# A change to a kernel

A Trainium2 kernel in Tile for eight cores. Each change is traced through the code before it is run; then its result is given, and at the end why.

## The inputs

From the reference program:

~~~python
D_MODEL = 2048
BATCH = 1
SEQ = 256
DEPTH = 2
CHUNK = 64
EPS = 1e-6
M_HEADS = 8
M_DV = D_MODEL // 2 // M_HEADS
M_DK = M_DV // 2
M_CONV = 4
G_HEADS = 4
G_DV = D_MODEL // 2 // G_HEADS
G_DK = G_DV // 2
G_RANK = 16
G_TAU = 16.0
S5_GROUP = 16
S5_GROUPS = D_MODEL // S5_GROUP
S5_STATE = 64
D_FF = ((8 * D_MODEL) // 3 + 127) // 128 * 128
FFN_CONV = 3
M_QK = M_HEADS * M_DK
M_V = M_HEADS * M_DV
G_QK = G_HEADS * G_DK
G_V = G_HEADS * G_DV
SPLITS = (M_QK, M_QK, M_V, M_V, M_HEADS, M_HEADS, G_QK, G_QK, G_V, G_V, G_RANK)
SPLIT_IDX = tuple(np.cumsum(SPLITS)[:-1].tolist())
IN_WIDTH = sum(SPLITS)
MIX_WIDTH = M_V + G_V
N_EVEN = (DEPTH + 1) // 2
N_ODD = DEPTH // 2
kernel_name = "hybrid_mlstm_gla_s5_streaming_encoder"
~~~

The reference program's inputs, by name, type and shape, before any split over the cores:

~~~text
x: bfloat16 [1, 256, 2048]
norm_mix: bfloat16 [2, 2048]
norm_ffn: bfloat16 [2, 2048]
ffn_w_up: bfloat16 [2, 2048, 11008]
ffn_conv_w: bfloat16 [2, 3, 11008]
ffn_conv_b: bfloat16 [2, 11008]
ffn_w_down: bfloat16 [2, 5504, 2048]
norm_final: bfloat16 [2048]
w_in: bfloat16 [1, 2048, 6176]
m_conv_w: bfloat16 [1, 4, 1024]
m_conv_b: bfloat16 [1, 1024]
m_b_igate: bfloat16 [1, 8]
m_b_fgate: bfloat16 [1, 8]
m_head_norm: bfloat16 [1, 1024]
g_w_gate: bfloat16 [1, 16, 512]
g_b_gate: bfloat16 [1, 512]
g_head_norm: bfloat16 [1, 1024]
w_out: bfloat16 [1, 2048, 2048]
s5_lambda_re: bfloat16 [1, 128, 64]
s5_lambda_im: bfloat16 [1, 128, 64]
s5_log_dt: bfloat16 [1, 128]
s5_b_re: bfloat16 [1, 128, 64, 16]
s5_b_im: bfloat16 [1, 128, 64, 16]
s5_c_re: bfloat16 [1, 128, 16, 64]
s5_c_im: bfloat16 [1, 128, 16, 64]
s5_d: bfloat16 [1, 2048]
s5_w_glu: bfloat16 [1, 2048, 2048]
s5_b_glu: bfloat16 [1, 2048]
~~~

## The kernel

This version passes the check below. Parts that the changes do not touch are left out, as marked.

~~~python
import contextlib
import itertools
import math
import ml_dtypes
import numpy as np
from concourse import mybir
import concourse.bass as bass
ALL = ("core_a", "core_b", "hbm")
GROUPS = [list(range(8))]
BF = mybir.dt.bfloat16
F32 = mybir.dt.float32
ALU = mybir.AluOpType
ACT = mybir.ActivationFunctionType
EPS = 1e-6
FW = 688
TWO_PI = 2.0 * math.pi
MAGIC = 1.5 * 2.0 ** 23
SIN_SCALE = 6.283185
ALIAS = {"es1": "an", "es2": "an2", "fin0": "u0"}
LNEXP = "natural_log_exp_and_others"
SILU = "silu_and_others"
GELU = "gelu_apprx_tanh_and_others"
# ... lines 23 to 42 left out
    same = blk[:, None] == blk[None, :]
# ... lines 44 to 53 left out
        for hd in range(2):
# ... lines 55 to 57 left out
OFFB = dict(ident=0, bd16=128, diag=256, inter=384)
OFF = dict(ident=0, neg=128, c64=256, tau=320)
NCONST = 325
def kernel(tc, ins, outs):
# ... lines 62 to 71 left out
    with es:
        wp = es.enter_context(tc.sbuf_pool(name="wp", bufs=1))
        sp = es.enter_context(tc.sbuf_pool(name="sp", bufs=1))
        tp = es.enter_context(tc.sbuf_pool(name="tp", bufs=3))
        pp = es.enter_context(tc.psum_pool(name="pp", bufs=1))
        class Ov:
            def __init__(self, pool):
                self.pool, self.pos, self.at = pool, {}, {}
            def __call__(self, chain, shape, dt, name):
                n = int(np.prod(shape[1:])) * (2 if dt == BF else 4)
                key = ALIAS.get(name, name)
                if key not in self.at:
                    self.at[key] = self.pos.get(chain, 0)
                    self.pos[chain] = self.at[key] + (n + 63) // 64 * 64
                return self.pool.tile(shape, dt, name=name, offset=self.at[key], tag="%s_%s" % (chain, name))
        ov1 = Ov(es.enter_context(tc.sbuf_pool(name="ov1", bufs=1)))
        ov2 = Ov(es.enter_context(tc.sbuf_pool(name="ov2", bufs=1)))
        def ps(shape, dt=F32, ring="b"):
            return pp.tile(shape, dt, name="p" + ring, tag="p" + ring, bufs=5 if ring == "a" else 3)
        V, S, G, T, Q = nc.vector, nc.scalar, nc.gpsimd, nc.tensor, nc.sync
        onesb = sp.tile([128, 128], BF, name="onesb")
        V.memset(onesb[:], 1.0)
        onesf = sp.tile([128, 128], F32, name="onesf")
# ... lines 95 to 99 left out
        cth = sp.tile([128, 512], BF, name="cth")
        S.dma_start(out=cth[:], in_=k_half[:, :])
        pr0 = sp.tile([16, 128], BF, name="pr0")
        S.dma_start(out=pr0[:], in_=ins["norm_mix"][0].rearrange("(a b) -> a b", b=128))
        ct = sp.tile([128, NCONST], F32, name="ct")
        S.preload_act_table_set(LNEXP)
        def cst(n, w):
            return ct[:, OFF[n]:OFF[n] + w]
        def csth(n):
            return cth[:, OFFB[n]:OFFB[n] + 128]
        identb = csth("ident")
        lamr8 = sp.tile([8, 3, 128], BF, name="lamr8")
        ld8 = sp.tile([8, 2], BF, name="ld8")
        braw = ov2("P", [128, 2, 8, 16], BF, "braw")
        cl = ov2("P", [128, 2, 2, 64], BF, "cl")
        pr1 = sp.tile([128, 128], BF, name="pr1")
        pr = sp.tile([128, 128], BF, name="pr")
        pr2 = sp.tile([128, 128], BF, name="pr2")
# ... lines 118 to 122 left out
        bif = sp.tile([8, 2], BF, name="bif")
# ... lines 124 to 127 left out
        gwg = sp.tile([16, 128], BF, name="gwg")
# ... lines 129 to 132 left out
        PN = dict(nf0=0, nf1=2, nm1=4, nfin=6, d=8, bglu=10)
# ... lines 134 to 153 left out
        wbig = wp.tile([128, 12288], BF, name="wbig")
        wqk = wbig[:, 0:4096].rearrange("p (k f) -> p k f", f=256)
        wvo = wbig[:, 4096:12288].rearrange("p (k f) -> p k f", f=512)
        wex = sp.tile([128, 16, 16], BF, name="wex")
        win = ins["w_in"]
        xown = ov1("M", [128, 2, 256], BF, "xown")
        KC = 4
# ... lines 161 to 170 left out
        wo = wp.tile([128, 16, 256], BF, name="wo", tag="wo")
        Q.dma_start(out=wo[:], in_=ins["w_out"][0].rearrange("(k p) f -> p k f", p=128))
        def cpar(l, kk, kind, i, q=slice(0, 128)):
            if kind == 2:
                c = 80 + l * 3 + kk if kk < 3 else 86 + l
            else:
                c = kind * 40 + ((l * 3 + kk) * 5 if kk < 3 else 30 + l * 5) + i
            return pc2[q, c:c + 1]
        W0_ = ins["ffn_w_up"]
        wA = wp.tile([128, 16, 512], BF, name="wA")
        wB = wp.tile([128, 16, 512], BF, name="wB")
        wC = wp.tile([128, 16, 384], BF, name="wC")
        G.memset(wC[:, :, 176:192], 0.0)
        G.memset(wC[:, :, 240:256], 0.0)
        def load_up(l, which, part=slice(None)):
            pieces = {"A": ((wA, 0, 0, 256), (wA, 256, 5504, 256)),
                      "B": ((wB, 0, 256, 256), (wB, 256, 5760, 256)),
                      "C": ((wC, 0, 512, 176), (wC, 256, 5504 + 512, 128), (wC, 192, 5504 + 640, 48))}[which][part]
            for (dst, o, c, w) in pieces:
                Q.dma_start(out=dst[:, :, o:o + w], in_=W0_[l, :, bass.ds(pid * FW + c, w)].rearrange("(k p) f -> p k f", p=128))
        load_up(0, "A")
        load_up(0, "B", slice(0, 1))
        Ez = sp.tile([128, 2, 4, 8, 2, 16], BF, name="Ez")
        Fz = sp.tile([128, 2, 5, 8, 2, 16], BF, name="Fz")
        G.memset(Ez[:], 0.0)
        G.memset(Fz[:], 0.0)
        epst = sp.tile([128, 1], F32, name="epst")
        V.memset(epst[:], EPS)
        halfpi = sp.tile([128, 1], F32, name="halfpi")
        V.memset(halfpi[:], math.pi / 2)
        def columns(name, rows):
            c = sp.tile([128, 128], F32, name=name)
            t_ = ps([128, 128], BF)
            T.transpose(t_[:], rows[:], identb)
            V.tensor_copy(c[:], t_[:])
            return c
        pc1 = sp.tile([128, 128], F32, name="pc1")
        rs0 = sp.tile([128, 2], F32, name="rs0")
        ss0 = sp.tile([128, 2, 2], F32, name="ss0")
        pc0 = sp.tile([128, 16], F32, name="pc0")
        mix = [sp.tile([128, 256], BF, name="mix%d" % j) for j in range(2)]
        h = [sp.tile([128, 256], F32, name="h%d" % j) for j in range(2)]
# ... lines 213 to 216 left out
        sg = ov1("M", [128, 2, 256], F32, "sg")
        def P(n, i=0):
            if n in PN1:
                return pc1[:, PN1[n] + i:PN1[n] + i + 1]
            return pc[:, PN[n] + i:PN[n] + i + 1]
        def rstd_from(dst, src, n, p=128):
            S.activation(dst, src, ACT.Ln, bias=epst[0:p, :], scale=1.0 / n)
            S.activation(dst, dst, ACT.Exp, scale=-0.5)
        def pin(ins):
            tc.keep_in_program_order(ins)
# ... lines 227 to 255 left out
        def params():
            t_ = ps([128, 128], BF)
            T.transpose(t_[:], pr1[:], identb)
            V.tensor_copy(pc1[:], t_[:])
        clb = ov2("P", [128, 4, 2, 64], BF, "clb")
        def residual():
            V.tensor_copy(lamr8[:, 2, :].rearrange("p (h n) -> p h n", h=2), ld8[:].unsqueeze(2).broadcast_to([8, 2, 64]))
            V.tensor_copy(clb[:], cl[:].rearrange("p r d n -> p (r d) n").unsqueeze(2).broadcast_to([128, 4, 2, 64]))
            t_ = ps([128, 2, 256], BF)
            for j in range(2):
                for tt in range(2):
                    T.transpose(t_[:, j, tt * 128:(tt + 1) * 128], xown[:, tt, j * 128:(j + 1) * 128], identb)
            for j in range(2):
                S.copy(h[j][:], t_[:, j])
        def project(hook):
            front()
            pq, pk, pe = ps([128, 256], F32, "a"), ps([128, 256], F32, "a"), ps([16, 256], F32, "a")
            pvo = [ps([128, 512], F32, "a") for _ in range(2)]
            res = dict(q=pq, k=pk, e=pe, vo=pvo)
            def qk_part(k):
                f = dict(start=(k == 0), stop=(k == 15))
                T.matmul(pq[:], lhsT=wqk[:, k, 0:128], rhs=uT[:, k], **f)
                T.matmul(pk[:], lhsT=wqk[:, k, 128:256], rhs=uT[:, k], **f)
            def vo_part(k):
                for tt in range(2):
                    T.matmul(pvo[tt][:], lhsT=uT[:, k, tt * 128:(tt + 1) * 128], rhs=wvo[:, k], start=(k == 0), stop=(k == 15))
            for c in range(4):
                if c == 3:
                    hook("mid", res)
                if c < 3:
                    for k in range(c * 4, c * 4 + 4):
# ... lines 287 to 289 left out
                if c == 0:
                    prb = ps([128, 256])
                    for tt in range(2):
                        T.matmul(prb[:, tt * 128:(tt + 1) * 128], lhsT=onesf[:], rhs=rsd[:, tt], start=True, stop=True)
                    V.tensor_copy(rbx[:], prb[:])
                    for k in range(16):
                        T.matmul(pe[:], lhsT=wex[:, k], rhs=uT[:, k], start=(k == 0), stop=(k == 15))
                    hook("ext", res)
                elif c == 3:
                    for k in range(12, 14):
                        vo_part(k)
                    hook("qk", res)
                    for k in range(14, 16):
                        vo_part(k)
                    hook("vo", res)
        def logsig(dst, z, t1, t2):
            V.scalar_tensor_tensor(t1, z, -1.0, z, op0=ALU.mult, op1=ALU.min)
            S.activation(t2, t1, ACT.Exp)
            S.activation(t2, t2, ACT.Ln, bias=1.0)
            V.scalar_tensor_tensor(dst, z, 0.0, t2, op0=ALU.min, op1=ALU.subtract)
        def table(name):
            tc.keep_in_program_order(S.preload_act_table_set(name))
        def finish(ytok, norm):
            t_ = ps([128, 2, 256], BF)
            for j in range(2):
                for tt in range(2):
                    T.transpose(t_[:, j, tt * 128:(tt + 1) * 128], ytok[:, tt, j * 128:(j + 1) * 128], identb)
            for j in range(2):
                lm = V.tensor_scalar(mix[j][:], t_[:, j], P(norm, j), None, op0=ALU.mult)
            with tc.issue_after(lm.ins):
                residual()
        mark = ov1.pos["M"]
        with tc.If(pid < 4) as cmp:
            dg = ov1("M", [128, 2, 4, 128], BF, "dg")
            qkp = ov1("M", [128, 2, 259], BF, "qkp")
            V.memset(qkp[:, :, 0:3], 0.0)
            one8 = ov1("M", [8, 2, 256], F32, "one8")
            V.memset(one8[:, 0], 1.0)
            V.memset(one8[:, 1], 0.0)
# ... lines 329 to 334 left out
            qk = ov1("M", [128, 2, 256], BF, "qk")
            Em_ = [ov1("M", [128, 384], F32, "Em%d" % hd) for hd in range(2)]
            ytok = ov1("M", [128, 2, 256], BF, "ytok")
            def hook(at, r):
                if at == "ext":
                    V.tensor_tensor(ex[:], r["e"][:], rbx[0:16, :], op=ALU.mult)
                    pin(V.tensor_copy(bif32[:], bif[:]))
                    pf = ps([8, 256])
                    T.matmul(pf[:], lhsT=ct[0:16, OFF["ident"] + 8:OFF["ident"] + 16], rhs=ex[:], start=True, stop=True)
                    z, t1, t2, B, a, M = (gr[:, i] for i in range(6))
                    V.tensor_scalar(z, pf[:], bif32[:, 1:2], None, op0=ALU.add)
# ... lines 346 to 352 left out
                    for i in range(2):
                        for s in range(4):
                            V.tensor_scalar(dg[:, i, s], identb, P("cw", s * 2 + i), None, op0=ALU.mult)
                elif at == "mid":
                    a, M = gr[:, 4], gr[:, 5]
                    pT = ps([128, 2, 8])
                    for tt in range(2):
                        T.matmul(pT[:, tt], lhsT=a[:, tt * 128:(tt + 1) * 128], rhs=ct[0:8, OFF["ident"]:OFF["ident"] + 8], start=True, stop=True)
                    V.tensor_copy(ate[:, 0], pT[:, :, bass.ds(pm * 2, 2)])
                    for hd in range(2):
                        pA = ps([128, 256])
                        T.matmul(pA[:], lhsT=selm[:, hd * 128:(hd + 1) * 128], rhs=M, start=True, stop=True)
                        E = Em_[hd]
                        V.scalar_tensor_tensor(E[:, 0:128], pA[:, 0:128], ate[:, 0, 0, hd:hd + 1], cst("neg", 128), op0=ALU.add, op1=ALU.min)
                        V.tensor_scalar(E[:, 128:256], pA[:, 128:256], ate[:, 0, 0, hd:hd + 1], None, op0=ALU.add)
                        V.scalar_tensor_tensor(E[:, 256:384], pA[:, 128:256], ate[:, 0, 1, hd:hd + 1], cst("neg", 128), op0=ALU.add, op1=ALU.min)
                        pin(S.activation(E[:], E[:], ACT.Exp, bias=nl8[:]))
                    V.tensor_scalar(rsh[:], rs0[:], 0.5, None, op0=ALU.mult)
                    table(SILU)
                elif at == "qk":
                    for i, n in enumerate("qk"):
# ... lines 374 to 377 left out
                        pin(S.activation(qk[:, i], pc_[:], ACT.Silu, bias=P("cb", i)))
                else:
                    for tt in range(2):
                        V.tensor_scalar(vt[:, tt, :, 0:128], r["vo"][tt][:, 0:256].rearrange("p (h d) -> p h d", h=2), rs0[:, tt:tt + 1], None, op0=ALU.mult)
                        pin(S.activation(sg[:, tt], r["vo"][tt][:, 256:512], ACT.Tanh, scale=rsh[:, tt:tt + 1]))
                    table(LNEXP)
                    em = gr[:, 1]
                    pT = ps([128, 2, 8])
                    for tt in range(2):
                        T.matmul(pT[:, tt], lhsT=em[:, tt * 128:(tt + 1) * 128], rhs=ct[0:8, OFF["ident"]:OFF["ident"] + 8], start=True, stop=True)
                    V.tensor_copy(ate[:, 1], pT[:, :, bass.ds(pm * 2, 2)])
            rsh = ov1("M", [128, 2], F32, "rsh")
            project(hook)
            den = ov1("M", [128, 2, 2], F32, "den")
            ssq = ov1("M", [128, 2, 2], F32, "ssq")
            jk = ov1("M", [128, 4, 128], BF, "jk")
            pN = [ps([128, 2, 129], F32, "a") for _ in range(2)]
            for hd in range(2):
                hp = slice(hd * 64, hd * 64 + 64)
                pS0, pS1 = ps([128, 256]), ps([128, 128])
                T.matmul(pS0[:], lhsT=qk[hp, 1, 0:128], rhs=qk[hp, 0, :], start=True, stop=True)
                T.matmul(pS1[:], lhsT=qk[hp, 1, 128:256], rhs=qk[hp, 0, 128:256], start=True, stop=True)
                W0 = tp.tile([128, 256], BF, name="W0", tag="tgs")
                W1 = tp.tile([128, 128], BF, name="W1", tag="tgy", bufs=2)
                V.tensor_tensor(W0[:], pS0[:], Em_[hd][:, 0:256], op=ALU.mult)
                V.tensor_tensor(W1[:], pS1[:], Em_[hd][:, 256:384], op=ALU.mult)
                T.matmul(pN[0][:, hd], lhsT=W0[:, 0:128], rhs=vt[:, 0, hd], start=True, stop=True)
                T.matmul(pN[1][:, hd], lhsT=W0[:, 128:256], rhs=vt[:, 0, hd], start=True, stop=False)
                T.matmul(pN[1][:, hd], lhsT=W1[:], rhs=vt[:, 1, hd], start=False, stop=True)
            V.tensor_scalar(sg[:], sg[:], 0.5, 0.5, op0=ALU.mult, op1=ALU.add)
            dn = ov1("M", [128, 2, 2], F32, "dn")
            for tt in range(2):
                V.tensor_copy(dn[:, tt], pN[tt][:, :, 128])
                for hd in range(2):
                    S.activation(jk[:, tt * 2 + hd], pN[tt][:, hd, 0:128], ACT.Square, accum_out=ssq[:, tt, hd:hd + 1])
            V.scalar_tensor_tensor(den[:], dn[:], -1.0, dn[:], op0=ALU.mult, op1=ALU.max)
            V.tensor_tensor(den[:], den[:], ate[:, 1], op=ALU.max)
            V.scalar_tensor_tensor(den[:], den[:], EPS, den[:], op0=ALU.mult, op1=ALU.mult)
            V.scalar_tensor_tensor(ssq[:], ssq[:], 1.0 / 128.0, den[:], op0=ALU.mult, op1=ALU.add)
            S.activation(ssq[:], ssq[:], ACT.Ln)
            S.activation(ssq[:], ssq[:], ACT.Exp, scale=-0.5)
            for tt in range(2):
                for hd in range(2):
                    c = slice(hd * 128, (hd + 1) * 128)
                    V.scalar_tensor_tensor(ytok[:, tt, c], pN[tt][:, hd, 0:128], ssq[:, tt, hd:hd + 1], sg[:, tt, c], op0=ALU.mult, op1=ALU.mult)
            finish(ytok, "mhn")
        ov1.pos["M"] = mark
        with cmp.Else():
            glr = ov1("M", [16, 256], BF, "glr")
            z = ov1("M", [128, 4, 256], F32, "z")
            Bz = ov1("M", [128, 257], F32, "Bz")
            ag = ov1("M", [128, 3, 256], F32, "ag")
            eg = ov1("M", [128, 3, 256], BF, "eg")
            er = [ov1("M", [128, 4, 128], BF, "er%d" % i) for i in range(3)]
            qb = ov1("M", [128, 2, 256], BF, "qb")
            rbq = ov1("M", [128, 256], F32, "rbq")
            CASES = ((0, 0), (0, 4), (1, 4))
            V.memset(Bz[:, 0:1], 0.0)
            V.memset(z[:, 3], 1.0)
            def hook2(at, r):
                if at == "ext":
# ... lines 439 to 441 left out
                    pZ = ps([128, 256])
                    T.matmul(pZ[:], lhsT=gwg[:], rhs=glr[:], start=True, stop=True)
                    V.tensor_scalar(z[:, 0], pZ[:], P("gbg"), None, op0=ALU.add)
                    logsig(z[:, 0], z[:, 0], z[:, 1], z[:, 2])
# ... lines 446 to 455 left out
                    for n, (st, i0) in enumerate(CASES):
                        ar = tp.tile([128, 4, 128], F32, name="ar", bufs=2)
# ... lines 458 to 462 left out
                        if i0 // 4 == st:
                            for i in range(4):
                                V.memset(er[n][:, i, 32 * i:128], 0.0)
                    table(SILU)
                elif at == "qk":
                    V.tensor_tensor(qb[:, 0], r["q"][:], rbq[:], op=ALU.mult)
                    V.tensor_tensor(qb[:, 1], r["k"][:], rbx[:], op=ALU.mult)
                elif at == "vo":
                    for tt in range(2):
                        V.tensor_scalar(vt[:, tt, :, 0:128], r["vo"][tt][:, 0:256].rearrange("p (h d) -> p h d", h=2), rs0[:, tt:tt + 1], None, op0=ALU.mult)
                        pin(S.activation(sg[:, tt], r["vo"][tt][:, 256:512], ACT.Silu, scale=rs0[:, tt:tt + 1]))
                    table(LNEXP)
            project(hook2)
            qq = ov1("M", [128, 3, 256], BF, "qq")
# ... lines 477 to 479 left out
            for n, (st, i0) in enumerate(CASES):
                kr = tp.tile([128, 4, 128], BF, name="kr", tag="ty")
                V.tensor_tensor(kr[:], er[n][:], qb[:, 1:2, st * 128:st * 128 + 128].broadcast_to([128, 4, 128]), op=ALU.mult)
                pI = ps([128, 128])
                for i in range(4):
                    T.matmul(pI[:, i * 32:(i + 1) * 32], lhsT=kr[:, i], rhs=qq[:, 0, (i0 + i) * 32:(i0 + i + 1) * 32], start=True, stop=True)
                W = tp.tile([128, 128], BF, name="W", tag="tgs")
                if i0 // 4 == st:
                    pD = ps([128, 128])
                    T.matmul(pD[:], lhsT=qq[:, 2, st * 128:st * 128 + 128], rhs=qq[:, 1, st * 128:st * 128 + 128], start=True, stop=True)
                    m2 = tp.tile([128, 128], F32, name="m2", tag="tvy", bufs=2)
                    V.tensor_tensor(m2[:], pD[:], csth("diag"), op=ALU.mult)
                    V.tensor_tensor(W[:], pI[:], m2[:], op=ALU.add)
                else:
                    S.copy(W[:], pI[:])
                Wt.append(W)
            pO = [ps([128, 256], F32, "a") for _ in range(2)]
            v2 = [vt[:, tt, :, 0:128] for tt in range(2)]
            T.matmul(pO[0][:], lhsT=Wt[0][:], rhs=v2[0], start=True, stop=True)
            T.matmul(pO[1][:], lhsT=Wt[1][:], rhs=v2[0], start=True, stop=False)
            T.matmul(pO[1][:], lhsT=Wt[2][:], rhs=v2[1], start=False, stop=True)
            sq_ = ov1("M", [128, 2], F32, "sq_")
            jk2 = ov1("M", [128, 2, 256], BF, "jk2")
            yt2 = ov1("M", [128, 2, 256], BF, "yt2")
            for tt in range(2):
                S.activation(jk2[:, tt], pO[tt][:], ACT.Square, accum_out=sq_[:, tt:tt + 1])
            rstd_from(sq_[:], sq_[:], 256.0)
            for tt in range(2):
                V.scalar_tensor_tensor(yt2[:, tt], pO[tt][:], sq_[:, tt:tt + 1], sg[:, tt], op0=ALU.mult, op1=ALU.mult)
            finish(yt2, "ghn")
        last_sent = []
        def gather(pairs, stream):
            with tc.collective(replica_groups=GROUPS, shared_outs=[d for d, _, _ in pairs], sems=len(pairs), stream=stream) as cc:
                incs = [cc.remote_dma_broadcast_einops(d, s, remote_sem=sem, repeat=pat) for (d, s, pat), sem in zip(pairs, cc.sems)]
                last_sent[:] = [cc.last_trigger]
                for (d, _, _), sem, inc in zip(pairs, cc.sems, incs):
                    cc.wait_inc(sem, inc, acquire=[d])
        AG = "R p a -> S p R a"
        def alltoall(dst, src):
            with tc.collective(replica_groups=GROUPS, shared_outs=[dst[:]], sems=1, stream="m") as cc:
                (recv,) = cc.sems
                inc = cc.remote_dma_broadcast_einops(dst[:], src[:], remote_sem=recv, rearrange="R p S f -> S p R f")
                cc.wait_inc(recv, inc, acquire=[dst[:]])
        def squares(j):
            s_ = sp.tile([128, 256], BF, name="sqb%d" % j)
            S.activation(s_[:], h[j][:], ACT.Square)
            return s_
        def send_rows(sq):
            pr1_ = ps([1, 256])
            for j in range(2):
                T.matmul(pr1_[:], lhsT=onesb[:, 0:1], rhs=sq[j][:], start=(j == 0), stop=(j == 1))
            row = sp.tile([1, 256], F32, name="row_")
            S.copy(row[:], pr1_[:])
            rows_ = sp.tile([8, 256], F32, name="rows_")
            gather([(rows_[:], row[:], "R p a -> S (R p) a")], "r")
            return rows_
        def rstd_rows(rows_):
            pb = ps([128, 256])
            (T.matmul(pb[:], lhsT=onesf[0:8, :], rhs=rows_[:], start=True, stop=True))
            rb = sp.tile([128, 256], F32, name="rb_")
            rstd_from(rb[:], pb[:], 2048.0)
            return rb
        wd = wbig[:].rearrange("p (k f) -> p k f", f=2048)
        ev = [sp.tile([128, 8, 256], BF, name="ev%d" % j) for j in range(2)]
        gather([(ev[j][:], mix[j][:], AG) for j in range(2)], "m")
        with tc.issue_after(last_sent[0].ins):
            G.memset(wd[:, 5], 0.0)
        pc = columns("pc", pr)
        pc2 = columns("pc2", pr2)
        t_ = ps([128, 3, 8], BF)
        for i in range(3):
            T.transpose(t_[:, i], lamr8[:, i], identb[0:8, 0:8])
        s5n = ov2("P", [128, 3, 8], F32, "s5n")
        V.tensor_copy(s5n[:], t_[:])
        tc_ = ps([128, 4, 128], BF)
        for i in range(4):
            T.transpose(tc_[:, i], clb[:, i].rearrange("p h n -> p (h n)"), identb)
        Cn = ov2("P", [128, 2, 8, 16], F32, "Cn")
        for hf in range(2):
            q = slice(hf * 64, hf * 64 + 64)
            V.tensor_copy(Cn[q].rearrange("p r j c -> p (r j) c"), tc_[q].rearrange("p i (j h c) -> p (i j) h c", j=4, h=2)[:, :, hf])
        ld = ov2("P", [128, 3, 8], F32, "ld")
# ... lines 562 to 568 left out
        xt = ov2("P", [128, 3, 8], F32, "xt")
        def fract(dst, src, k):
            V.tensor_scalar(k, src, MAGIC, None, op0=ALU.add)
            V.tensor_scalar(k, k, MAGIC, None, op0=ALU.subtract)
            V.tensor_tensor(dst, src, k, op=ALU.subtract)
# ... lines 574 to 583 left out
        tg = sp.tile([128, 2, 40], F32, name="tg")
        trig = sp.tile([128, 3, 512], BF, name="trig")
        def sines():
            pin(S.activation(tg[:, 1], an[:, 0:40], ACT.Sin, scale=SIN_SCALE))
            pin(S.activation(tg[:, 0], an2[:, 0:40], ACT.Sin, scale=-SIN_SCALE, bias=halfpi[:]))
            pin(S.activation(trig[:, 1], an[:, 40:552], ACT.Sin, scale=SIN_SCALE))
            pin(S.activation(trig[:, 2], an[:, 40:552], ACT.Sin, scale=-SIN_SCALE))
            pin(S.activation(trig[:, 0], an2[:, 40:552], ACT.Sin, scale=-SIN_SCALE, bias=halfpi[:]))
        Pw = ov2("P", [128, 2, 5, 8], F32, "Pw")
        dec = sp.tile([128, 8, 64], F32, name="dec")
# ... lines 594 to 623 left out
        be = [Bq[:, i].unsqueeze(1).broadcast_to([128, 4, 8, 16]) for i in range(2)]
        ce_ = [Cn[:, i].unsqueeze(1).broadcast_to([128, 5, 8, 16]) for i in range(2)]
        def e_part(eng):
            pb = [Pw[:, i, 0:4].unsqueeze(3).broadcast_to([128, 4, 8, 16]) for i in range(2)]
            for ri in range(2):
                eng.tensor_tensor(es1[:], pb[0], be[ri], op=ALU.mult)
                eng.tensor_tensor(es2[:], pb[1], be[1 - ri], op=ALU.mult)
                for hf in range(2):
                    q = slice(hf * 64, hf * 64 + 64)
                    eng.tensor_tensor(Ez[q, ri, :, :, hf], es1[q], es2[q], op=(ALU.subtract, ALU.add)[ri])
# ... lines 634 to 649 left out
        hn = [sp.tile([128, 256], F32, name="hn%d" % j) for j in range(2)]
        def scaled_residual(j, norm):
            S.activation(hn[j][:], h[j][:], ACT.Copy, scale=P(norm, j))
        def send(j, g):
            u = ov1("L", [128, 8, 256], BF, "u%d" % j)
            gather([(u[:], g[:], AG)], "mn"[j])
            return u
        def warm(n):
            last = next(i for i in reversed(nc.cur_bb.bb.instructions) if i.engine == mybir.EngineType.PE)
            pw = ps([128, 512])
            with tc.issue_after(last):
                for _ in range(n):
                    T.matmul(pw[:], lhsT=identb, rhs=cth[:], start=True, stop=True)
        def contract(po, wt, c0, kk, act, first, last):
            for i, R in enumerate(range(8)):
                m = T.matmul(po[:], lhsT=wt[:, R * 2 + kk, c0:c0 + 128], rhs=act[:, R], start=(first and i == 0), stop=(last and i == 7))
            return m
        def gated(dst, src):
            return G.tensor_copy(dst, src)
        for j in range(2):
# ... lines 670 to 674 left out
        for j in range(2):
            contract(po[j], wo, j * 128, 0, ev[0], True, False)
        sq, u = [], []
        for j in range(2):
            contract(po[j], wo, j * 128, 1, ev[1], False, True)
            g = tp.tile([128, 256], BF, name="gh")
            V.scalar_tensor_tensor(g[:], po[j][:], P("nf0", j), hn[j][:], op0=ALU.mult, op1=ALU.add)
            u.append(send(j, g))
            last_scaled[:] = [V.tensor_tensor(h[j][:], h[j][:], po[j][:], op=ALU.add)]
            sq.append(squares(j))
        warm(8)
        wg = wp.tile([128, 16, 256], BF, name="wg", tag="wo")
        actt = ov1("L", [128, 6, 256], BF, "actt")
        V.memset(actt[:, 5], 0.0)
        UP = [(wA, 0, 0, 0), (wA, 256, 1, 0), (wA, 128, 0, 1), (wA, 384, 1, 1),
              (wB, 0, 0, 2), (wB, 256, 1, 2), (wB, 128, 0, 3), (wB, 384, 1, 3),
              (wC, 128, 2, 0), (wC, 0, 0, 4), (wC, 256, 1, 4)]
        NB = 5
        def load_down(l, gate):
            W = ins["ffn_w_down"]
            gt = gated(wd[0:1, 0, 0:1], gate)
            Q.dma_start(out=wd[:, 0:5], in_=W[l, 0:640].rearrange("(k p) f -> p k f", p=128))
            Q.dma_start(out=wd[0:48, 5], in_=W[l, 640:688])
            return gt
        Em = sp.tile([128, 2, 4, 2, 128], BF, name="Em")
        tapw = sp.tile([128, 2, 4, 128], BF, name="tapw")
        def operators():
            for ri in range(2):
                t_ = ps([128, 8, 128], BF)
                for ta in range(4):
                    for d in range(2):
                        T.transpose(t_[:, ta * 2 + d], Ez[:, ri, ta, d * 4:d * 4 + 4].rearrange("p j h q -> p (j h q)"), identb)
                S.copy(Em[:, ri].rearrange("p t d n -> p (t d) n"), t_[:])
        def tap_operators():
            for d in range(2):
                pt = ps([128, 4, 128])
                for ri in range(2):
                    T.matmul(pt[:], lhsT=Ez[:, ri, 0, d * 4:d * 4 + 4].rearrange("p j h q -> p (j h q)"),
                             rhs=Fz[:, ri, 0:4, d * 4:d * 4 + 4].rearrange("p t j h q -> p t (j h q)"), start=(ri == 0), stop=(ri == 1))
                V.tensor_tensor(tapw[:, d], pt[:], csth("bd16").unsqueeze(1).broadcast_to([128, 4, 128]), op=ALU.mult)
                V.scalar_tensor_tensor(tapw[:, d, 0], cst("ident", 128), P("d", d), tapw[:, d, 0], op0=ALU.mult, op1=ALU.add)
        def ffn(l, u, sq, after):
            pu = {}
            for i in range(NB):
                pu[i] = ps([128, 256], F32, "a")
                m = contract(pu[i], UP[i][0], UP[i][1], 0, u[0], True, False)
                if i == 0:
                    with tc.issue_after(m.ins):
                        rows_ = send_rows(sq)
                if i == 2:
                    with tc.issue_after(m.ins):
                        rb = rstd_rows(rows_)
            table(SILU)
            for o in (0, 192, 256):
                gated(wC[0:1, 0, o:o + 1], rows_[0:1, 0:1])
            load_up(l, "C")
            gt = load_down(l, rows_[0:1, 0:1])
            gs = None
            for i, (wt, c0, kind, n) in enumerate(UP):
                if i not in pu:
                    pu[i] = ps([128, 256], F32, "a")
                    contract(pu[i], wt, c0, 0, u[0], True, False)
                contract(pu[i], wt, c0, 1, u[1], False, True)
                a = tp.tile([128, 256], F32, name="a", tag="ta")
                V.tensor_tensor(a[:], pu[i][:], rb[:], op=ALU.mult)
                y = tp.tile([128, 256], F32, name="y", tag="ty")
                S.activation(y[:], a[:], ACT.Identity, bias=cpar(l, 3, kind, n), scale=cpar(l, 2, kind, n))
                V.scalar_tensor_tensor(y[:, 1:], a[:, 0:255], cpar(l, 1, kind, n), y[:, 1:], op0=ALU.mult, op1=ALU.add)
                def last(dst, q=slice(0, 128)):
                    V.scalar_tensor_tensor(dst[:, 2:], a[q, 0:254], cpar(l, 0, kind, n, q), y[q, 2:], op0=ALU.mult, op1=ALU.add)
                if kind == 2:
                    gy = tp.tile([128, 256], F32, name="gy", tag="tgy", bufs=2)
                    V.tensor_copy(gy[0:48, 0:2], y[0:48, 0:2])
                    last(gy[0:48], slice(0, 48))
                    vy = tp.tile([128, 256], F32, name="vy", tag="tvy", bufs=2)
                    V.tensor_copy(vy[0:48, 0:2], y[64:112, 0:2])
                    last(vy[0:48], slice(64, 112))
                    S.activation(gy[0:48], gy[0:48], ACT.Silu)
                    V.tensor_tensor(actt[0:48, 5], gy[0:48], vy[0:48], op=ALU.mult)
                elif kind == 0:
                    last(y)
                    gs = tp.tile([128, 256], F32, name="gs", tag="tgs")
                    S.activation(gs[:], y[:], ACT.Silu)
                else:
                    last(y)
                    V.tensor_tensor(actt[:, n], gs[:], y[:], op=ALU.mult)
                if l == 0 and i == 0:
                    sines()
                    powers_and_coefficients()
                    with tc.issue_after(gt.ins):
                        f_part(G, slice(0, 2))
                        f_part(G, slice(2, 5))
                        e_part(G)
                if l == 0 and i == 3:
                    load_up(1, "A")
            table(LNEXP)
            rcv = []
            res = []
            def reduce_part(j):
                if j == 0:
                    eng = V
                    t4 = ov1("L", [128, 4, 256], F32, "t4")
                    pin(eng.tensor_tensor(t4[:], rcv[0][:, 0:4], rcv[0][:, 4:8], op=ALU.add))
                    pin(eng.tensor_tensor(t4[:, 0:2], t4[:, 0:2], t4[:, 2:4], op=ALU.add))
                    pin(eng.tensor_tensor(t4[:, 0], t4[:, 0], t4[:, 1], op=ALU.add))
                    pin(eng.tensor_tensor(h[0][:], h[0][:], t4[:, 0], op=ALU.add))
                else:
                    pf = ps([128, 256])
                    for r in range(8):
                        T.matmul(pf[:], lhsT=identb, rhs=rcv[j][:, r], start=(r == 0), stop=(r == 7))
                    V.tensor_tensor(h[j][:], h[j][:], pf[:], op=ALU.add)
                res.append(after(j))
            KO = (0, 1, 2, 3, 5, 4)
            for j in range(2):
                part = ov1("L", [128, 8, 256], BF, "part%d" % j)
                for r in range(8):
                    if j == 1 and r == 4:
                        reduce_part(0)
                    pd = ps([128, 256], F32, "a")
                    for f in KO:
                        dm = T.matmul(pd[:], lhsT=wd[:, f, r * 256 + j * 128:r * 256 + (j + 1) * 128], rhs=actt[:, f], start=(f == KO[0]), stop=(f == KO[-1]))
                    if r % 2 == 0:
                        vc = V.tensor_copy(part[:, r], pd[:])
                        if j == 1 and r >= 4:
                            pin(vc)
                    else:
                        S.copy(part[:, r], pd[:])
                rcv.append(ov1("L", [128, 8, 256], BF, "rcv%d" % j))
                alltoall(rcv[j], part)
            if l == 0:
                with tc.issue_after(dm.ins):
                    operators()
            warm(4)
            reduce_part(1)
            return res
        sq = ffn(0, u, sq, squares)
        rows_ = send_rows(sq)
        tap_operators()
        rb = rstd_rows(rows_)
        for (t, o) in ((wg[0:1, 0, 0:1], 0), (wB[0:1, 0, 0:1], 0), (wB[0:1, 0, 256:257], 0)):
            gated(t, rows_[0:1, 0:1])
        Q.dma_start(out=wg[:], in_=ins["s5_w_glu"][0].rearrange("(k p) f -> p k f", p=128))
        load_up(1, "B")
        us = [sp.tile([128, 256], BF, name="us%d" % j) for j in range(2)]
# ... lines 819 to 823 left out
        for d in range(2):
            for jj in range(4):
                q = slice(32 * jj, 32 * jj + 32)
                for ri in range(2):
                    for s in range(4):
                        T.matmul(pV[jj][:, d, ri], lhsT=Em[q, ri, 3 - s, d], rhs=uv[d][q, :, s],
                                 start=(s == 0), stop=(s == 3), tile_position=(32 * jj, 0))
                dst = Vs[d][:, :, jj * 64:(jj + 1) * 64]
                if d == 0 and jj % 2 == 0:
                    V.tensor_copy(dst, pV[jj][:, d])
                else:
                    S.copy(dst, pV[jj][:, d])
        table(GELU)
        yg = [sp.tile([128, 256], BF, name="yg%d" % d) for d in range(2)]
        yh = [sp.tile([128, 2, 256], F32, name="yh%d" % d) for d in range(2)]
        wa = [ov2("W", [128, 2, 256], BF, "wa%d" % d) for d in range(2)]
        wb = [ov2("W", [128, 2, 256], BF, "wb%d" % d) for d in range(2)]
        wy = [ov2("W", [128, 2, 256], BF, "wy%d" % d) for d in range(2)]
        def cross(eng, d, src):
            for r in range(2):
                eng.tensor_tensor(wb[d][:, r], src[:, 1 - r], trig[:, 1 + r, d * 256:d * 256 + 256], op=ALU.mult)
        cross(G, 1, Vs[1])
        for d in range(2):
            co = trig[:, 0, d * 256:d * 256 + 256].unsqueeze(1).broadcast_to([128, 2, 256])
            if d == 0:
                V.tensor_tensor(wa[d][:], Vs[d][:], co, op=ALU.mult)
                cross(V, d, Vs[d])
            else:
                G.tensor_tensor(wa[d][:], Vs[d][:], co, op=ALU.mult)
            V.tensor_tensor(wa[d][:], wa[d][:], wb[d][:], op=ALU.add)
# ... lines 854 to 862 left out
                V.memset(Xs[:, :, :, 0:1], 0.0)
            py = ps([128, 64, 4])
            for ta in range(4):
                T.matmul(py[:, :, ta:4], lhsT=tapw[:, d, ta], rhs=uv[d][:, :, 0:4 - ta], start=(ta == 0), stop=False, skip_group_check=True)
            for jj in range(4):
                q = slice(32 * jj, 32 * jj + 32)
                for ta in range(4):
                    for ri in range(2):
                        T.matmul(py[q, :, ta], lhsT=Fz[:, ri, ta + 1, d * 4 + jj].rearrange("p h q -> p (h q)"), rhs=Xs[:, ri, jj], start=False,
                                 stop=(jj == 3 and ta == 3 and ri == 1), skip_group_check=True, tile_position=(0, 32 * jj))
            S.activation(yg[d][:], py[:].rearrange("p c s -> p (c s)"), ACT.Gelu_apprx_tanh)
            gather([(ev[d][:], yg[d][:], AG)], "mn"[d])
            warm(5 if d == 0 else 3)
            G.tensor_scalar(yh[d][:, 0], yg[d][:], 0.5, None, op0=ALU.mult)
            G.tensor_scalar(yh[d][:, 1], yg[d][:], P("nf1", d), 0.5, op0=ALU.mult, op1=ALU.mult)
            scaled_residual(d, "nf1")
        hb = sp.tile([128, 2], F32, name="hb")
        V.tensor_scalar(hb[:], pc[:, PN["bglu"]:PN["bglu"] + 2], 0.5, None, op0=ALU.mult)
        po = [ps([128, 256], F32, "a") for _ in range(2)]
        for j in range(2):
            contract(po[j], wg, j * 128, 0, ev[0], True, False)
        sq, u, ths = [], [], []
        for j in range(2):
            contract(po[j], wg, j * 128, 1, ev[1], False, True)
            th_ = tp.tile([128, 256], F32, name="th_", tag="ta")
            S.activation(th_[:], po[j][:], ACT.Tanh, bias=hb[:, j:j + 1], scale=0.5)
            g = tp.tile([128, 256], BF, name="gh")
            V.scalar_tensor_tensor(yh[j][:, 1], th_[:], 1.0, yh[j][:, 1], op0=ALU.add, op1=ALU.mult)
            V.tensor_tensor(g[:], hn[j][:], yh[j][:, 1], op=ALU.add)
            u.append(send(j, g))
            ths.append(th_)
        for j in range(2):
            pin(V.scalar_tensor_tensor(yh[j][:, 0], ths[j][:], 1.0, yh[j][:, 0], op0=ALU.add, op1=ALU.mult))
            V.tensor_tensor(h[j][:], h[j][:], yh[j][:, 0], op=ALU.add)
            sq.append(squares(j))
        warm(9)
        table(LNEXP)
        fin = [ov1("L", [128, 8, 2, 128], BF, "fin0"), ov1("L", [128, 8, 130], F32, "fin1")]
        def final_piece(j):
            s_ = squares(j)
            hf_ = tp.tile([128, 256], BF, name="hf_", tag="gh")
            V.tensor_scalar(hf_[:], h[j][:], P("nfin", j), None, op0=ALU.mult)
            t_ = ps([128, 2, 128], BF)
            for tt in range(2):
                T.transpose(t_[:, tt], hf_[:, tt * 128:(tt + 1) * 128], identb)
            if j == 0:
                o_ = sp.tile([128, 256], BF, name="fo0")
                V.tensor_copy(o_[:], t_[:].rearrange("p t d -> p (t d)"))
                gather([(fin[0][:].rearrange("p r t d -> p r (t d)"), o_[:], AG)], "n")
                return s_
            o_ = sp.tile([128, 130], F32, name="fo1")
            V.tensor_copy(o_[:, 0:128].bitcast(BF), t_[:].rearrange("p t d -> p (t d)"))
            pt_ = ps([128, 2])
            for tt in range(2):
                for jj in range(2):
                    T.matmul(pt_[:, tt:tt + 1], lhsT=(sq0[0] if jj == 0 else s_)[:, tt * 128:(tt + 1) * 128], rhs=onesb[:, 0:1], start=(jj == 0), stop=(jj == 1))
            V.tensor_copy(o_[:, 128:130], pt_[:])
            gather([(fin[1][:], o_[:], AG)], "m")
            return s_
        sq0 = []
        def fin_after(j):
            s_ = final_piece(j)
            sq0.append(s_)
            return s_
        ffn(1, u, sq, fin_after)
        ssf = sp.tile([128, 2], F32, name="ssf")
        V.tensor_reduce(ssf[:], fin[1][:, :, 128:130].rearrange("p r t -> p t r"), axis=mybir.AxisListType.X, op=ALU.add)
        rstd_from(ssf[:], ssf[:], 2048.0)
        of = ov1("L", [128, 2, 8, 2, 128], BF, "of")
        f1 = fin[1][:, :, 0:128].bitcast(BF).rearrange("p r (t d) -> p r t d", t=2)
        for tt in range(2):
            for c in range(2):
                r = slice(c * 4, c * 4 + 4)
                for (o, src) in ((0, fin[0][:, r, tt]), (1, f1[:, r, tt])):
                    if (tt, c) == (1, 0):
                        S.activation(of[:, tt, r, o], src, ACT.Copy, scale=ssf[:, tt:tt + 1])
                    else:
                        V.tensor_scalar(of[:, tt, r, o], src, ssf[:, tt:tt + 1], None, op0=ALU.mult)
                (S if (tt, c) == (1, 0) else Q).dma_start(out=out[0, tt * 128:(tt + 1) * 128, c * 1024:(c + 1) * 1024], in_=of[:, tt, r].rearrange("p r j d -> p (r j d)"))
~~~

## The check

Each version is built for the chip and then run in the instruction-level simulator with its race detector on. The run must end, and the outputs must be finite and agree with the reference within bounds. A version can fail by a data race, a semaphore race, a deadlock, NaN or inf, wrong values, a read of memory that it has not written, or a refusal by the build. The simulator fills memory that was never written with NaN and refuses most reads of bytes that still belong to an earlier tile. Tile gives a tile its slot at its first write; tiles of one tag take their slots in the order in which the code first writes them, while other ready work may be reordered; a deadlock over slots is found when the kernel is built. The race detector takes semaphore waits and drains, with what follows from them, as order. Queue order serves between TensorE's matmuls and transposes, except in the row-tile case below; on another engine it does not order a compute instruction's write after an earlier compute instruction's read, whatever the distance. It also counts as data races, when nothing orders them, two engines on one PSUM bank and 32-partition quadrant, reads included; two matmuls from different row tiles of one tiling mode into one bank and quadrant; and two Pool instructions in which different Q7 cores both read or both write the same 16 partitions, the cores being counted from each operand's start partition. A wait on an engine's compute instruction covers its earlier compute instructions. Most reads of SBUF or PSUM bytes last written under another tensor's name are refused, padding included.

## Change 1, to the kernel above

~~~diff
--- before.py
+++ after.py
@@ -309,11 +309,13 @@
             V.scalar_tensor_tensor(dst, z, 0.0, t2, op0=ALU.min, op1=ALU.subtract)
         def table(name):
             tc.keep_in_program_order(S.preload_act_table_set(name))
-        def finish(ytok, norm):
-            t_ = ps([128, 2, 256], BF)
+        def finish(ytok, norm, rstd):
+            dgn = ov1("M", [128, 2, 2, 128], BF, "dgn_" + norm)
+            t_ = ps([128, 2, 256])
             for j in range(2):
                 for tt in range(2):
-                    T.transpose(t_[:, j, tt * 128:(tt + 1) * 128], ytok[:, tt, j * 128:(j + 1) * 128], identb)
+                    V.tensor_scalar(dgn[:, tt, j], identb, rstd(tt, j), None, op0=ALU.mult)
+                    T.matmul(t_[:, j, tt * 128:(tt + 1) * 128], lhsT=ytok[:, tt, j * 128:(j + 1) * 128], rhs=dgn[:, tt, j], start=True, stop=True)
             for j in range(2):
                 lm = V.tensor_scalar(mix[j][:], t_[:, j], P(norm, j), None, op0=ALU.mult)
             with tc.issue_after(lm.ins):
@@ -410,17 +412,15 @@
                 V.tensor_copy(dn[:, tt], pN[tt][:, :, 128])
                 for hd in range(2):
                     S.activation(jk[:, tt * 2 + hd], pN[tt][:, hd, 0:128], ACT.Square, accum_out=ssq[:, tt, hd:hd + 1])
+            for tt in range(2):
+                V.tensor_tensor(ytok[:, tt].rearrange("p (h d) -> p h d", h=2), pN[tt][:, :, 0:128], sg[:, tt].rearrange("p (h d) -> p h d", h=2), op=ALU.mult)
             V.scalar_tensor_tensor(den[:], dn[:], -1.0, dn[:], op0=ALU.mult, op1=ALU.max)
             V.tensor_tensor(den[:], den[:], ate[:, 1], op=ALU.max)
             V.scalar_tensor_tensor(den[:], den[:], EPS, den[:], op0=ALU.mult, op1=ALU.mult)
             V.scalar_tensor_tensor(ssq[:], ssq[:], 1.0 / 128.0, den[:], op0=ALU.mult, op1=ALU.add)
             S.activation(ssq[:], ssq[:], ACT.Ln)
             S.activation(ssq[:], ssq[:], ACT.Exp, scale=-0.5)
-            for tt in range(2):
-                for hd in range(2):
-                    c = slice(hd * 128, (hd + 1) * 128)
-                    V.scalar_tensor_tensor(ytok[:, tt, c], pN[tt][:, hd, 0:128], ssq[:, tt, hd:hd + 1], sg[:, tt, c], op0=ALU.mult, op1=ALU.mult)
-            finish(ytok, "mhn")
+            finish(ytok, "mhn", lambda tt, j: ssq[:, tt, j:j + 1])
         ov1.pos["M"] = mark
         with cmp.Else():
             glr = ov1("M", [16, 256], BF, "glr")
@@ -503,10 +503,9 @@
             yt2 = ov1("M", [128, 2, 256], BF, "yt2")
             for tt in range(2):
                 S.activation(jk2[:, tt], pO[tt][:], ACT.Square, accum_out=sq_[:, tt:tt + 1])
+                V.tensor_tensor(yt2[:, tt], pO[tt][:], sg[:, tt], op=ALU.mult)
             rstd_from(sq_[:], sq_[:], 256.0)
-            for tt in range(2):
-                V.scalar_tensor_tensor(yt2[:, tt], pO[tt][:], sq_[:, tt:tt + 1], sg[:, tt], op0=ALU.mult, op1=ALU.mult)
-            finish(yt2, "ghn")
+            finish(yt2, "ghn", lambda tt, j: sq_[:, tt:tt + 1])
         last_sent = []
         def gather(pairs, stream):
             with tc.collective(replica_groups=GROUPS, shared_outs=[d for d, _, _ in pairs], sems=len(pairs), stream=stream) as cc:
@@ -721,6 +720,8 @@
                 if i == 0:
                     with tc.issue_after(m.ins):
                         rows_ = send_rows(sq)
+                    if l == 1:
+                        table(LNEXP)
                 if i == 2:
                     with tc.issue_after(m.ins):
                         rb = rstd_rows(rows_)
@@ -783,7 +784,8 @@
                     for r in range(8):
                         T.matmul(pf[:], lhsT=identb, rhs=rcv[j][:, r], start=(r == 0), stop=(r == 7))
                     V.tensor_tensor(h[j][:], h[j][:], pf[:], op=ALU.add)
-                res.append(after(j))
+                if l == 0 or j == 1:
+                    res.append(after(j))
             KO = (0, 1, 2, 3, 5, 4)
             for j in range(2):
                 part = ov1("L", [128, 8, 256], BF, "part%d" % j)
@@ -801,6 +803,8 @@
                         S.copy(part[:, r], pd[:])
                 rcv.append(ov1("L", [128, 8, 256], BF, "rcv%d" % j))
                 alltoall(rcv[j], part)
+            if l == 1:
+                res.append(after(0))
             if l == 0:
                 with tc.issue_after(dm.ins):
                     operators()
@@ -872,7 +876,7 @@
                                  stop=(jj == 3 and ta == 3 and ri == 1), skip_group_check=True, tile_position=(0, 32 * jj))
             S.activation(yg[d][:], py[:].rearrange("p c s -> p (c s)"), ACT.Gelu_apprx_tanh)
             gather([(ev[d][:], yg[d][:], AG)], "mn"[d])
-            warm(5 if d == 0 else 3)
+            warm(4 if d == 0 else 3)
             G.tensor_scalar(yh[d][:, 0], yg[d][:], 0.5, None, op0=ALU.mult)
             G.tensor_scalar(yh[d][:, 1], yg[d][:], P("nf1", d), 0.5, op0=ALU.mult, op1=ALU.mult)
             scaled_residual(d, "nf1")
@@ -896,8 +900,7 @@
             V.tensor_tensor(h[j][:], h[j][:], yh[j][:, 0], op=ALU.add)
             sq.append(squares(j))
         warm(9)
-        table(LNEXP)
-        fin = [ov1("L", [128, 8, 2, 128], BF, "fin0"), ov1("L", [128, 8, 130], F32, "fin1")]
+        fin = [ov1("L", [128, 8, 2, 128], BF, "fin0"), ov1("L", [128, 8, 2, 128], BF, "fin1")]
         def final_piece(j):
             s_ = squares(j)
             hf_ = tp.tile([128, 256], BF, name="hf_", tag="gh")
@@ -910,15 +913,12 @@
                 V.tensor_copy(o_[:], t_[:].rearrange("p t d -> p (t d)"))
                 gather([(fin[0][:].rearrange("p r t d -> p r (t d)"), o_[:], AG)], "n")
                 return s_
-            o_ = sp.tile([128, 130], F32, name="fo1")
-            V.tensor_copy(o_[:, 0:128].bitcast(BF), t_[:].rearrange("p t d -> p (t d)"))
-            pt_ = ps([128, 2])
-            for tt in range(2):
-                for jj in range(2):
-                    T.matmul(pt_[:, tt:tt + 1], lhsT=(sq0[0] if jj == 0 else s_)[:, tt * 128:(tt + 1) * 128], rhs=onesb[:, 0:1], start=(jj == 0), stop=(jj == 1))
-            V.tensor_copy(o_[:, 128:130], pt_[:])
-            gather([(fin[1][:], o_[:], AG)], "m")
+            rows_.append(send_rows([sq0[0], s_]))
+            o_ = sp.tile([128, 256], BF, name="fo1")
+            V.tensor_copy(o_[:], t_[:].rearrange("p t d -> p (t d)"))
+            gather([(fin[1][:].rearrange("p r t d -> p r (t d)"), o_[:], AG)], "m")
             return s_
+        rows_ = []
         sq0 = []
         def fin_after(j):
             s_ = final_piece(j)
@@ -926,14 +926,15 @@
             return s_
         ffn(1, u, sq, fin_after)
         ssf = sp.tile([128, 2], F32, name="ssf")
-        V.tensor_reduce(ssf[:], fin[1][:, :, 128:130].rearrange("p r t -> p t r"), axis=mybir.AxisListType.X, op=ALU.add)
-        rstd_from(ssf[:], ssf[:], 2048.0)
+        pt_ = ps([128, 2])
+        for tt in range(2):
+            T.matmul(pt_[:, tt:tt + 1], lhsT=rows_[0][:, tt * 128:(tt + 1) * 128], rhs=onesf[0:8, 0:1], start=True, stop=True)
+        rstd_from(ssf[:], pt_[:], 2048.0)
         of = ov1("L", [128, 2, 8, 2, 128], BF, "of")
-        f1 = fin[1][:, :, 0:128].bitcast(BF).rearrange("p r (t d) -> p r t d", t=2)
         for tt in range(2):
             for c in range(2):
                 r = slice(c * 4, c * 4 + 4)
-                for (o, src) in ((0, fin[0][:, r, tt]), (1, f1[:, r, tt])):
+                for (o, src) in ((0, fin[0][:, r, tt]), (1, fin[1][:, r, tt])):
                     if (tt, c) == (1, 0):
                         S.activation(of[:, tt, r, o], src, ACT.Copy, scale=ssf[:, tt:tt + 1])
                     else:
~~~

### Trace

1. Hunks in diff order.
- `finish` takes a third argument `rstd`. It adds `dgn_<norm>` (`[128,2,2,128]` BF, 1024 bytes per partition, chain "M"), makes `t_` an F32 PSUM tile on ring "b", and replaces four transposes with four matmuls against scaled identities.
- The mLSTM branch forms `ytok` as `pN * sg` before `ssq` is complete. The old four scaled writes go.
- The GLA branch does likewise with `yt2`.
- `ffn`: `table(LNEXP)` is added at `i == 0` when `l == 1`.
- `reduce_part`: `after(j)` is skipped for `l == 1, j == 0`. `after(0)` is called after both `alltoall` calls.
- `warm(5...)` becomes `warm(4...)`.
- The old `table(LNEXP)` before `fin` goes. `fin1` becomes `[128,8,2,128]` BF.
- `final_piece(1)` sends rows through `send_rows`, and `fo1` becomes `[128,256]` BF. `rows_ = []` is new.
- The tail builds `pt_` from `rows_[0]`. `f1` goes.

2. `finish` algebra. `T.matmul(t_[:, j, tt*128...], lhsT=ytok[:, tt, j*128...], rhs=dgn[:, tt, j])` has K = 128 tokens, M = 128 features, N = 128 tokens. `dgn` is `identb` times a per-partition (per-token) scalar, so out[d, t] = ytok[t, d] * rstd[t]. That is the transposed and normalised value.
For mLSTM the scalar is `ssq[:, tt, j:j+1]`. Head hd occupies columns hd*128 to hd*128+127, so feature block j is head j and the index is right. For GLA there is one head of 256 features, and `sq_[:, tt:tt+1]` ignores j correctly.

3. PSUM in `finish`. `t_` is 2*256*4 = 2048 bytes, exactly one bank. Does `start=True` on four matmuls in one bank destroy earlier blocks? The Trainium skill's PSUM page says that flag clears status bits over the bank and not the data. Each block is a single overwriting matmul with nothing to accumulate later, so the four blocks survive. Each matmul writes 128 columns, within the 512 limit. The `mix` writes then read F32 PSUM on VectorE, which is legal.

4. Operands. `V.tensor_scalar(dgn[:, tt, j], identb, rstd(tt, j), None, op0=ALU.mult)` has a BF input and an F32 `[P,1]` scalar, all at partition 0, in SBUF. `V.tensor_tensor(ytok..., pN[tt][:, :, 0:128], sg...)` has one PSUM input and one SBUF input. The `pN` view is [128,2,128] with row step 129, matching the (h d) views of `ytok` and `sg`. The Trainium skill allows at most one tensor input from PSUM, and that is kept.

5. Are the moved reads ready? `sg` gets its 0.5/0.5 affine above the loop, so the early multiply sees the sigmoid. `pN` is complete there, and it is also read by `S.activation(... ACT.Square ...)`. Two engines on one bank would collide, but these are tracked Tile accesses to one tensor and are serialised. In GLA, `sg` is Silu output written in `hook2`, and `pO` is finished.

6. Precision. `ytok` is now rounded before normalisation, and rstd is rounded to bf16 in the diagonal. bf16 has the exponent range of F32, so unnormalised sizes do not overflow. `ssq` comes from Exp of a finite Ln, and zeros in the diagonal times finite values stay zero. The added relative error is about 2^-9 per token, the size of the bf16 roundings already around it.

7. Space for `dgn`. Chain "M" grows by 1024 bytes. Chain "L" starts at the same offset 0 and holds u0, u1, part0, part1, rcv0, rcv1, t4 (7*4096), actt 3072, fin1 4096 and of 8192, which is 44032 bytes. The printed "M" tiles of either branch come to well under that, so the pool extent should not grow. `dgn_mhn` and `dgn_ghn` are written whole, 128 columns per (tt, j), under their own names before the matmul reads them.

8. `table(LNEXP)` at `i == 0`. Does anything on ScalarE need the LNEXP set earlier? Between the removed and added positions, the unscheduled source has `squares` (already before the old load) and `S.copy(row...)`. Ln and Exp first come in `rstd_rows` at `i == 2`, after the new load. `table(SILU)` follows the loop. The Trainium skill says copies are in every set and that a back-end pass places any needed load, so a reordering around the preload costs time, not values.

9. `reduce_part` order. For `l == 1`: at j = 1, r = 4, `reduce_part(0)` updates `h[0]` and skips `after`. After the j = 1 `alltoall`, `after(0)` runs `final_piece(0)` and `sq0 = [s0]`. Then `warm(4)`, and `reduce_part(1)` updates `h[1]` and calls `after(1)`. `final_piece(1)` reads `sq0[0]`, which exists. For `l == 0` the condition is true for both j, so `res` keeps its two entries.

10. Names. Could `rows_` in `final_piece` be the wrong object? `ffn` assigns its own local `rows_`. `final_piece` only calls `.append`, so it uses the kernel-level name, rebound to `[]` before `ffn(1, ...)`. After the call `rows_[0]` is the `[8,256]` tile returned by `send_rows`. `rstd_rows` takes its argument by parameter.

11. Slots for the fourth `send_rows`. `row_` and `rows_` have one slot each. The previous `rows_` (in `ffn(1)`) is read by `rstd_rows`, the `gated` copies and `load_down`, all earlier in code and none depending on the final rows. So the slot frees without a cycle. `sqb0` and `sqb1` were last read by that earlier `send_rows`, also finished by dependence.

12. Ring "b" near the end, three slots: t_ of piece 0, pw, pf, t_ of piece 1, pr1_, pt_. `t_` of piece 1 must live until `V.tensor_copy(o_[:], t_[:]...)`, which is now written after `send_rows`. While it lives only `pr1_` is needed beside it, and the copy waits only for the transposes. pw has no reader, and pf is freed by the add into `h[1]`. `warm(4)` now takes piece 0's transpose as its last PE instruction; that transpose depends on `rcv0`, not on anything after `warm`. No cycle.

13. Collectives. Program order is the same on all cores: alltoall m, alltoall m, gather n (fin0), gather r (rows), gather m (fin1). Each send depends on local data and earlier receives, never on a later one. Could a peer write `rows_` or `fin0` (the bytes of `u0`) while they are read? Both are declared in `shared_outs`, and `cc.wait_inc(..., acquire=[d])` takes the receive. `fin0` now goes later than before. The "r" gather uses `rows_` as its three predecessors did, each with a semaphore from its own `cc.sems`.

14. `fin1`: 8*256*2 = 4096 bytes, all written by the gather with pattern "R p a -> S p R a" from a `[128,256]` source. The `fin[1][:, r, tt]` reads have shape [128,4,128], matching `fin[0]` and `of[:, tt, r, o]`. Does any reader of columns 128:130 remain? The `tensor_reduce` and `f1` are both gone.

15. Tail. `T.matmul(pt_[:, tt:tt+1], lhsT=rows_[0][:, tt*128...], rhs=onesf[0:8, 0:1])` has K = 8, M = 128, N = 1, both F32. It sums the eight cores' rows per token. `rstd_rows` uses the same pair of tensors in the other roles, for the same sum. Each column is its own start/stop group, and starting column 1 clears bits but leaves column 0's data. `rstd_from(ssf[:], pt_[:], 2048.0)` reads PSUM on ScalarE and writes all of `ssf` before its readers.

16. Forecast. No step yields a fault. The riskiest new access is the reuse of `rows_` by a fourth broadcast that peers write remotely. It is covered by `shared_outs=[d for d, _, _ in pairs]` and by `acquire=[d]`, ahead of the `pt_` matmuls. Next is the N = 1 F32 matmul, whose form breaks no stated rule. Left-out lines of the hooks are not relied on. The version is expected to pass.

Verdict before the run: it passes the check (chance of passing: 83 in 100).

### Result

The version passed the check.

## Why change 1 passed

A near version deadlocked:

~~~text
concourse.bass_interp.DeadlockException: Deadlock detected!
Tile dgn_816 (needed by I-818, InstTensorScalarPtr from kernel.py::317) is waiting for a slot of tag 'M_dgn' of pool 'ov1' (bufs=1); live tiles on the bytes of that tag's free slots: yt2_809.
If tiles on the same bytes must be live at the same time, give one of them other bytes, for example with offset= or a larger ring window.
Core 0, ins I-819, InstMatmult from kernel.py::318 deadlocked waiting for instruction I-818, InstTensorScalarPtr from kernel.py::317 to complete in instruction I-819
[cut]
~~~

From that version to this one:

~~~diff
--- before.py
+++ after.py
@@ -311,5 +311,5 @@
             tc.keep_in_program_order(S.preload_act_table_set(name))
         def finish(ytok, norm, rstd):
-            dgn = ov1("M", [128, 2, 2, 128], BF, "dgn")
+            dgn = ov1("M", [128, 2, 2, 128], BF, "dgn_" + norm)
             t_ = ps([128, 2, 256])
             for j in range(2):
~~~

The place most likely to break is `dgn = ov1("M", [128, 2, 2, 128], BF, "dgn_" + norm)`, since `finish` is called in both arms. In the code, `Ov` fixes an offset once per name (`if key not in self.at`). `ov1.pos["M"] = mark` rewinds only the cursor, so a name first used in the If arm keeps that arm's offset in the Else arm.

The near version used the single name "dgn". Its Else call therefore got the offset that followed `dn` in the mLSTM layout, where the GLA layout has put `yt2`. The message names this pair: `dgn_816` waits for a slot of 'M_dgn' while `yt2_809` is live on those bytes. `yt2` can be released only after the matmul that takes it as `lhsT`. That matmul (I-819) waits for I-818, which must write `dgn`, its `rhs`, so the wait is a cycle.

With `"dgn_" + norm`, "dgn_ghn" is a new key and is placed at the Else cursor, just past `yt2`; "dgn_mhn" stays past `dn`. Both operands of the matmul can then be live together. The rule comes from the code; the message confirms the overlap. The exact offsets need left-out tiles.

On a chip. No chip run of this version is shown, and a pass in the simulator leaves that open.

The trace in hindsight. Step 7 came nearest. It says the two `dgn` tiles are written "under their own names", which is true, but it tests only growth and written bytes. It never asks where `Ov` places a name that both arms use. Step 16 therefore ranks the `rows_` broadcast as riskiest, while the near version's deadlock lay in the name of `dgn`. The pass was forecast without closing that risk.

The recount agrees: `dgn` 1024 bytes; chain "L" 28672 + 3072 + 4096 + 8192 = 44032. The "M" total in step 7 uses printed tiles only, so it rests partly on left-out lines. The pass settles, for this check, the doubts over ring "b" slots, the fourth `send_rows` and the rounding.

To carry over. When a helper called from both arms allocates through a name-keyed offset cache, and the cursor is rewound between the arms, check that each arm's call uses its own name, or that the cached offset misses every tile live with it in the other arm.
